# A change to a kernel

A Trainium2 kernel in Tile for eight cores. Each change is traced through the code before it is run; then its result is given, and at the end why.

## The inputs

From the reference program:

~~~python
D_MODEL = 1024
BATCH = 1
SEQ = 2048
DEPTH = 1
EXPAND = 2
D_INNER = EXPAND * D_MODEL
D_SB = D_INNER // 2
D_SSD = D_INNER - D_SB
SB_HEAD_DIM = 64
SB_HEADS = D_SB // SB_HEAD_DIM
SB_BLOCK = 128
SSD_HEAD_DIM = 64
SSD_HEADS = D_SSD // SSD_HEAD_DIM
SSD_GROUPS = 2
SSD_STATE = 128
SSD_CHUNK = 128
CONV_W = 4
CONV_DIM = D_SSD + 2 * SSD_GROUPS * SSD_STATE
D_IN_PROJ = 4 * D_SB + D_SSD + CONV_DIM + SSD_HEADS
EPS = 1e-6
kernel_name = "hymba_stickbreaking_ssd_layer"
_drawn_inputs = setup_float32
def setup_float32(seed: int = 0) -> dict:
    key = jax.random.key(0)
    ks = jax.random.split(key, 14)
    f32 = jnp.float32
    x = jax.random.normal(ks[0], (BATCH, SEQ, D_MODEL), f32)
    norm_w = 1.0 + 0.02 * jax.random.normal(ks[1], (DEPTH, D_MODEL), f32)
    w_in = jax.random.normal(ks[2], (DEPTH, D_MODEL, D_IN_PROJ), f32) * D_MODEL ** -0.5
    q_norm_w = 1.0 + 0.02 * jax.random.normal(ks[3], (DEPTH, SB_HEAD_DIM), f32)
    k_norm_w = 1.0 + 0.02 * jax.random.normal(ks[4], (DEPTH, SB_HEAD_DIM), f32)
    conv_w = jax.random.normal(ks[5], (DEPTH, CONV_W, CONV_DIM), f32) * CONV_W ** -0.5
    conv_b = 0.01 * jax.random.normal(ks[6], (DEPTH, CONV_DIM), f32)
    u = jax.random.uniform(ks[7], (DEPTH, SSD_HEADS), f32)
    dt0 = jnp.exp(u * (math.log(0.1) - math.log(0.001)) + math.log(0.001))
    dt_bias = dt0 + jnp.log(-jnp.expm1(-dt0))
    A_log = jnp.log(jax.random.uniform(ks[8], (DEPTH, SSD_HEADS), f32, minval=1.0, maxval=16.0))
    D_skip = 1.0 + 0.02 * jax.random.normal(ks[9], (DEPTH, SSD_HEADS), f32)
    sb_norm_w = 1.0 + 0.02 * jax.random.normal(ks[10], (DEPTH, D_SB), f32)
    ssd_norm_w = 1.0 + 0.02 * jax.random.normal(ks[11], (DEPTH, D_SSD), f32)
    w_out = jax.random.normal(ks[12], (DEPTH, D_INNER, D_MODEL), f32) * D_INNER ** -0.5
    return {"x": x, "norm_w": norm_w, "w_in": w_in, "q_norm_w": q_norm_w,
            "k_norm_w": k_norm_w, "conv_w": conv_w, "conv_b": conv_b,
            "dt_bias": dt_bias, "A_log": A_log, "D_skip": D_skip,
            "sb_norm_w": sb_norm_w, "ssd_norm_w": ssd_norm_w, "w_out": w_out}
def setup_float32(seed=0):
    import zlib
    import numpy as np
    out = dict(_drawn_inputs(seed))
    spreads = {}
    factors = {'q_norm_w': 8.0,
     'k_norm_w': 8.0,
     'conv_b': 7.279,
     'D_skip': 7.032,
     'sb_norm_w': 5.843,
     'ssd_norm_w': 5.686}
    for name, (base, spread) in spreads.items():
        noise = np.random.default_rng([zlib.crc32(name.encode()), seed]).standard_normal(out[name].shape)
        drawn = base * np.exp(spread * noise) if base else spread * noise
        out[name] = __import__('jax').numpy.asarray(drawn.astype(out[name].dtype))
    for name, factor in factors.items():
        out[name] = (out[name] * factor).astype(out[name].dtype)
    return out
def setup_inputs():
    return {k: jnp.asarray(v).astype(jnp.bfloat16) for k, v in setup_float32(0).items()}
~~~

## The kernel

This version passes the check below. Parts that the changes do not touch are left out, as marked.

~~~python
from concourse import bass, mybir
F32 = mybir.dt.float32
BF = mybir.dt.bfloat16
AF = mybir.ActivationFunctionType
ALU = mybir.AluOpType
AX = mybir.AxisListType
EPS = 1e-6
NEG = -29952.0
def input_shard_spec():
    return {}
def hi16(ap):
    names = " ".join("abcd"[i] for i in range(len(ap.shape) - 2))
    v = ap.bitcast(BF)
    return v.rearrange(f"p {names} (f two) -> p {names} f two", two=2)[..., 1]
def kernel(tc, ins, outs):
# ... lines 16 to 18 left out
    groups = [list(range(8))]
# ... lines 20 to 22 left out
    def after(inst, prev):
        tc.add_manual_dep(inst.ins, prev.ins.name, NoSync, reason="engine order")
    from itertools import cycle
    stream = cycle(range(4))
    from contextlib import ExitStack
    es = ExitStack()
    with es, nc.allow_non_contiguous_dma(reason="small parameter loads"):
        cst = es.enter_context(tc.tile_pool(name="cst", bufs=1))
        per = es.enter_context(tc.tile_pool(name="per", bufs=1))
        ps = es.enter_context(tc.tile_pool(name="ps", bufs=1, space=PS))
# ... lines 33 to 39 stand in the diff
        xo = st[:, 0]
        nc.sync.dma_start(out=xo[:, 0, :], in_=x[0, bass.ds(pid * 128, 128), :])
        nc.scalar.dma_start(out=xo[:, 1, :], in_=x[0, bass.ds(pid_act * 128 + 1024, 128), :])
        ident = cst.tile([128, 128], BF, name="ident")
        nc.gpsimd.memset(ident[:], 0.0)
        nc.gpsimd.affine_select(out=ident[:], in_=ident[:], compare_op=ALU.not_equal, fill=1.0, base=0, pattern=[[-1, 128]], channel_multiplier=1)
        mhalf = cst.tile([128, 8], F32, name="mhalf")
# ... lines 47 to 49 left out
        W1 = per.tile([128, 8, 386], BF, name="W1", tag="W1", bufs=1)
        W2 = per.tile([128, 8, 256], BF, name="W2", tag="W2", bufs=1)
        W3 = per.tile([128, 8, 192], BF, name="W3", tag="W3", bufs=1)
        grp4 = pid // 4 * 4
        def wload(dst, off):
            n = dst.shape[2]
# ... lines 56 to 61 left out
        for i, nm in enumerate(("dt_bias", "A_log", "D_skip")):
            nc.sync.dma_start(out=hp[:, i, :], in_=ins[nm][0:1, bass.ds(pid * 2, 2)].to_broadcast([128, 2]))
# ... lines 64 to 68 left out
        def rsq(dst, src, scale, n):
            a = nc.gpsimd.tensor_scalar(out=dst, in0=src, scalar1=scale, scalar2=EPS, op0=ALU.mult, op1=ALU.add)
            return a, nc.gpsimd.tensor_tensor(out=dst, in0=dst, in1=mhalf[:, 0:n], op=ALU.pow)
        def late_loads(behind):
            ld = []
            ld.append(wload(W3[:, :, 0:128], pid * 128 + 5120))
            ld.append(wload(W3[:, :, 128:160], pid * 32 + 6144))
            ld.append(wload(W3[:, :, 160:192], pid * 32 + 6400))
            for i, rows, off in ((0, slice(0, 128), pid * 128), (1, slice(0, 32), pid * 32 + 1024), (1, slice(32, 64), pid * 32 + 1280)):
# ... lines 78 to 86 left out
        hT = [per.tile([128, 8, 8, 128], BF, name=f"hT{p}", tag="big", bufs=2) for p in range(2)]
        hown = [st[:, 1, p, :].rearrange("p (k t) -> p k t", k=8) for p in range(2)]
        for p in range(2):
# ... lines 90 to 103 left out
            with tc.collective(replica_groups=groups, stream=next(stream), shared_outs=[hT[p][:]], sems=1) as cc:
                (rs,) = cc.sems
                inc = cc.remote_dma_broadcast_einops(hT[p][:].rearrange("p r k t -> p r (k t)"), st[:, 1, p, :], remote_sem=rs, repeat="R p f -> S p R f")
# ... lines 107 to 110 left out
        ones = cst.tile([128, 128], BF, name="ones")
# ... lines 112 to 115 left out
        after(nc.gpsimd.affine_select(out=ntri[:], in_=nones[:], compare_op=ALU.is_gt, fill=0.0, base=0, pattern=[[-1, 128]], channel_multiplier=1), pw)
# ... lines 117 to 119 left out
        after(nc.gpsimd.affine_select(out=sbmask[:], in_=zero[:], compare_op=ALU.is_gt, fill=NEG, base=0, pattern=[[1, 128]], channel_multiplier=-1), pw)
        sdmask = cst.tile([128, 128], BF, name="sdmask")
        after(nc.gpsimd.affine_select(out=sdmask[:], in_=zero[:], compare_op=ALU.is_ge, fill=NEG, base=0, pattern=[[1, 128]], channel_multiplier=-1), pw)
# ... lines 123 to 125 left out
        after(nc.gpsimd.affine_select(out=triuf[:], in_=onesf[:], compare_op=ALU.is_ge, fill=0.0, base=0, pattern=[[1, 128]], channel_multiplier=-1), pw)
# ... lines 127 to 136 left out
        def proj_qkv(T):
            acc = mmt("pqkv")
# ... lines 139 to 141 left out
            raw, sq = rs_[:, 0], rs_[:, 1]
# ... lines 143 to 145 left out
            nc.vector.tensor_tensor(out=dtr[:, T, :], in0=acc[:, 384:386], in1=hp[:, 0, :], op=ALU.add)
            nc.scalar.activation(sq.rearrange("p a b -> p (a b)"), rf, AF.Square)
            ss = cst.tile([128, 4], F32, name="ssq", tag="ssq", bufs=4)
            red = nc.vector.tensor_reduce(ss[:], sq, axis=AX.X, op=ALU.add)
            rq = cst.tile([128, 4], F32, name="rq", tag="rq", bufs=4)
            rsq(rq[:], ss[:], 1.0 / 64, 4)
            def scaled(nxt=None):
                qn = spp.tile([128, 4, 64], BF, name="qn", tag="qn", bufs=4)
                i = nc.vector.tensor_tensor(out=qn[:], in0=raw, in1=rq[:].unsqueeze(2).to_broadcast([128, 4, 64]), op=ALU.mult)
# ... lines 155 to 158 left out
        def turn_qk(T, qn):
            tq = mmt("tq", BF, tag="tp", bufs=1)
# ... lines 161 to 163 left out
            sl = slice(T * 128, T * 128 + 128)
            for h in range(2):
                hs = slice(64 * h, 64 * h + 64)
                nc.vector.tensor_scalar(out=qz[h][hs, sl], in0=tq[hs, 0:128], scalar1=wqk[hs, :], scalar2=None, op0=ALU.mult)
            nc.scalar.copy(kT[:, sl], tq[:, 128:256])
        xbc_t = per.tile([128, 3, 2048], BF, name="xbc", tag="xbc", bufs=1)
# ... lines 170 to 173 left out
        def late_constants(behind):
            after(nc.vector.tensor_copy(onwf[:], onw[:]), behind)
            for i, n in enumerate(NCH):
                after(nc.vector.tensor_copy(cwf[0:n, i, :], cw[0:n, i, :]), behind)
                dgs[i] = spp.tile([128, 4, 128], BF, name="dg", tag="dg", bufs=2)
                for t in range(4):
                    nc.vector.tensor_scalar(out=dgs[i][0:n, t, 0:n], in0=ident[0:n, 0:n], scalar1=cwf[0:n, i, t:t + 1], scalar2=None, op0=ALU.mult)
        U = {}
        NCH = (128, 64)
        conv_out = [xbc[0], None]
        def proj_xbc(i, q4):
# ... lines 185 to 192 stand in the diff
            u = spp.tile([128, 516], BF, name="U", tag="U", bufs=3)
            if q4 == 0:
                nc.vector.memset(u[0:n, 0:3], 0.0)
            else:
                nc.vector.tensor_copy(u[0:n, 0:3], U[i, q4 - 1][0:n, 512:515])
            (nc.scalar.copy if i else nc.vector.tensor_copy)(u[0:n, 3:515], acc[0:n, :])
            U[i, q4] = u
        def conv(i, q4):
            n = NCH[i]
            cv = mmt("cv")
            for t in range(4):
                nc.tensor.matmul(cv[0:n, :], lhsT=dgs[i][0:n, t, 0:n], rhs=U[i, q4][0:n, t:t + 512], start=(t == 0), stop=(t == 3))
            co = conv_out[i][:, 512 * q4:512 * q4 + 512]
            if i:
                nc.scalar.activation(co, cv[0:n, :], AF.Identity, bias=cwf[0:n, i, 4:5])
            else:
                nc.vector.tensor_scalar(out=co, in0=cv[0:n, :], scalar1=cwf[0:n, i, 4:5], scalar2=None, op0=ALU.add)
            if (i, q4) == (1, 3):
                share_bc()
        bcd = nc.dram_tensor("bc_all", [512, 2048], BF)
        def share_bc():
            with tc.collective(replica_groups=groups, stream=next(stream), shared_outs=[bcd[:, :]], sems=1) as cc:
                (rs,) = cc.sems
                inc = cc.remote_dma_broadcast_einops(bcd[:, :], conv_out[1], remote_sem=rs, repeat="R p f -> S (R p) f")
# ... lines 217 to 219 left out
                for r in range(4):
                    nc.sync.dma_start(out=xbc[1 + k][32 * r:32 * r + 32, :], in_=bv[bass.ds(grp4 + r, 1), k, :, :].rearrange("o p f -> (o p) f"))
        zh = per.tile([128, 16, 256], BF, name="zh", tag="st", bufs=1)
        def proj_z(T):
            acc = mmt("pz")
            for k in range(8):
# ... lines 226 to 231 stand in the diff
            for J in range(Q + 1):
# ... lines 233 to 238 stand in the diff
                        Et[Q, J, h] = per.tile([128, 2048], BF, name=f"E{Q}{J}{h}", tag="Eo", bufs=4)[:]
        DOFF = [0, 512, 896, 1152]
        def evw(Q, J, h, b):
            if J == Q:
                return Et[Q, J, h][:, DOFF[b]:DOFF[b] + 512 - 128 * b], 128 * b
            return Et[Q, J, h][:, 512 * b:512 * b + 512], 0
        G = {}
        Yd = {}
        class Step:
            def __init__(self, u, Q, j1, h):
                self.u, self.Q, self.j1, self.h = u, Q, j1, h
                self.diag = j1 >= 4 * Q
                self.offs = [max(0, 128 * (j - 4 * Q)) for j in (j1, j1 - 1)]
            def first(self):
                S = spp.tile([128, 1024], F32, name="S", tag="S", bufs=4)
                self.z, self.S = [], []
                at = 0
                Q, h = self.Q, self.h
                for a in range(2):
# ... lines 258 to 261 left out
                    if self.diag:
                        nc.tensor.matmul(z[:, 0:128], lhsT=ident[:], rhs=sbmask[:], start=False, stop=True, skip_group_check=True)
                    nc.scalar.activation(S[:, at:at + n], z[:, 0:n], AF.Softplus)
                    self.z.append(z)
                    self.S.append(S[:, at:at + n])
                    at += n
                self.out = None
                self.Y = [None, self.S[0]]
                if self.diag:
                    last = self.j1 % 4 == 1
                    if last:
                        self.Y[0] = Yd[Q, h]
                        self.Y[1] = self.grow(Yd[Q, h], self.S[0])
# ... lines 275 to 283 stand in the diff
                nc.gpsimd.tensor_copy(Y2[:, 0:128], S[:, 0:128])
                nc.gpsimd.tensor_tensor(out=Y2[:, 128:n], in0=Y, in1=S[:, 128:n], op=ALU.add)
                return Y2[:, 0:n]
            def second(self):
                for a in range(2):
                    z, S, Y = self.z[a], self.S[a], self.Y[a]
                    n = S.shape[1]
                    nc.tensor.matmul(z[:, 0:n], lhsT=ntri[:], rhs=hi16(S), start=False, stop=True, skip_group_check=True)
                    if Y is not None:
                        nc.tensor.matmul(z[:, n - Y.shape[1]:n], lhsT=nones[:], rhs=hi16(Y), start=False, stop=True, skip_group_check=True)
                    j = self.j1 - a
                    nc.vector.tensor_tensor(out=evw(self.Q, j // 4, self.h, j % 4)[0], in0=z[:, 0:n], in1=S, op=ALU.subtract)
# ... lines 296 to 303 stand in the diff
            else:
                nc.vector.tensor_tensor(out=G[Q][:, J - 1, :], in0=cs[:, 0:8], in1=G[Q][:, J, :], op=ALU.add)
        def gates(Q):
            z4 = zh[:, 4 * Q:4 * Q + 4, :]
            nc.scalar.activation(z4, z4, AF.Silu)
        def silu_xbc(i, hf):
# ... lines 310 to 316 stand in the diff
            with tc.collective(replica_groups=groups, stream=next(stream), shared_outs=[dst], sems=1) as cc:
                (rs,) = cc.sems
                inc = cc.remote_dma_broadcast_einops(dst, gsend[:], remote_sem=rs, rearrange="R p S f -> S p R f")
                cc.wait_inc(rs, inc, acquire=[dst])
        def send4(i, g, Q):
            tp = mmt("tg", BF, tag="tp", bufs=1)
            for a in range(4):
                nc.tensor.transpose(tp[:, a * 128:(a + 1) * 128], g[:, a, :], ident[:])
            gsend = lat.tile([128, 8, 64], BF, name="gs", tag="gs", bufs=2)
            nc.vector.tensor_copy(gsend[:].rearrange("p a b -> p (a b)"), tp[:, 0:512])
            exchange(i, Q, gsend)
        oacc, Gq = {}, {}
        def exp_g(Q):
            if Q > 0:
                Gq[Q] = cst.tile([128, 6, 2, 4], F32, name=f"G{Q}")
                nc.scalar.activation(Gq[Q][:, 0:2 * Q].rearrange("p a b c -> p (a b c)"), G[Q][:, 0:2 * Q, :].rearrange("p a b -> p (a b)"), AF.Exp, scale=-1.0)
        def exp_e(Q, J, h):
            E = Et[Q, J, h]
            nc.scalar.activation(E, E, AF.Exp)
        def pv(Q, J, half):
            o = mmt("o")
            ov = o[:].rearrange("p (i h d) -> p i h d", i=4, h=2)
            for i in range(4):
                for h in range(2):
                    bs = [b for b in half if J < Q or b <= i]
                    for n, b in enumerate(bs):
                        e, off = evw(Q, J, h, b)
                        nc.tensor.matmul(ov[:, i, h, :], lhsT=e[:, i * 128 - off:i * 128 - off + 128], rhs=v[:, 4 * J + b, 64 * h:64 * h + 64],
                                         start=(n == 0), stop=(n == len(bs) - 1))
            if J == Q:
                oacc[Q] = lat.tile([128, 4, 2, 64], F32, name="oacc", tag="oacc", bufs=2)
                nc.vector.tensor_copy(oacc[Q][:], ov)
            else:
                acc = oacc[Q]
# ... lines 351 to 357 stand in the diff
                for half in ((2, 3), (0, 1)):
                    r.append((0.6, lambda J=J, half=half: pv(Q, J, half)))
            return r
        def attn_end(Q):
            g = lat.tile([128, 4, 128], BF, name="gsb", tag="gb", bufs=1)
            nc.vector.tensor_tensor(out=g[:], in0=oacc[Q][:].rearrange("p i h d -> p i (h d)"), in1=zh[:, 4 * Q:4 * Q + 4, 0:128], op=ALU.mult)
            return lambda: send4(0, g, Q)
        dts = per.tile([128, 32], F32, name="dts")
        ab = cst.tile([128, 2], F32, name="ab")
        dtb = dts[:].rearrange("p (a b) -> p a b", b=2)
        dA = lat.tile([128, 16, 2], F32, name="dA")
        dAh = lat.tile([128, 32], BF, name="dAh")
        dAl = lat.tile([128, 32], BF, name="dAl")
        acs = lat.tile([128, 32], F32, name="acs")
        ea = lat.tile([128, 16, 2], F32, name="ea")
        de = lat.tile([128, 16, 2], F32, name="de")
        dec = lat.tile([128, 16, 2], F32, name="dec")
        diagD = cst.tile([128, 128], BF, name="diagD")
        state = lat.tile([128, 128], F32, name="state")
        fl = lambda t: t[:].rearrange("p a b -> p (a b)")
        nab = cst.tile([128, 2], F32, name="nab")
        def ssd_da():
            nc.vector.tensor_tensor(out=dA[:], in0=dtb, in1=nab[:].unsqueeze(1).to_broadcast([128, 16, 2]), op=ALU.mult)
            nc.vector.tensor_copy(dAh[:], fl(dA))
            nc.vector.tensor_tensor(out=dAl[:], in0=fl(dA), in1=dAh[:], op=ALU.subtract)
        def ssd_setup():
            a1 = mmt("a1", tag="cs", bufs=1)
            nc.tensor.matmul(a1[:, 0:32], lhsT=triuf[:], rhs=fl(dA), start=True, stop=True)
            a2 = mmt("a2")
            nc.tensor.matmul(a2[:, 0:32], lhsT=onesf[:], rhs=fl(dA), start=True, stop=True)
            nc.vector.tensor_copy(acs[:], a1[:, 0:32])
            dd = lat.tile([128, 32], F32, name="dd")
            nc.vector.tensor_tensor(out=dd[:], in0=a2[:, 0:32], in1=acs[:], op=ALU.subtract)
            nc.scalar.activation(fl(de), dd[:], AF.Exp)
            nc.scalar.activation(fl(ea), acs[:], AF.Exp)
            nc.scalar.activation(fl(dec), a2[:, 0:32], AF.Exp)
# ... lines 394 to 400 stand in the diff
            c2 = 2 * p2
            if p2 % 4 == 0:
                La.append(per.tile([128, 4, 2, 2, 128], BF, name=f"L{p2 // 4}", tag=("W1", "L1")[p2 // 4], bufs=1))
            ar = mmt("ar")
            for a in range(4):
                ch = c2 * 2 + a
                sl = ar[:, a * 128:(a + 1) * 128]
                nc.tensor.matmul(sl, lhsT=dAh[:, ch:ch + 1].to_broadcast([128, 128]), rhs=triu[:], start=True, stop=False)
                nc.tensor.matmul(sl, lhsT=dAl[:, ch:ch + 1].to_broadcast([128, 128]), rhs=triu[:], start=False, stop=False)
                nc.tensor.matmul(sl, lhsT=ident[:], rhs=sdmask[:], start=False, stop=True)
            seg = k2("seg", [128, 4, 128])
            nc.vector.tensor_tensor(out=seg[:], in0=ar[:].rearrange("p (a t) -> p a t", a=4), in1=acs[:, c2 * 2:c2 * 2 + 4].unsqueeze(2).to_broadcast([128, 4, 128]), op=ALU.subtract)
            Lt[p2] = La[p2 // 4][:, p2 % 4], seg
        def ssd_exp(p2):
            L, seg = Lt[p2]
            nc.scalar.activation(L.rearrange("p c h t -> p (c h t)"), seg[:].rearrange("p a t -> p (a t)"), AF.Exp)
        def ssd_a(p2):
            cb = mmt("cb")
            for a in range(2):
                cs = slice((2 * p2 + a) * 128, (2 * p2 + a) * 128 + 128)
# ... lines 421 to 427 stand in the diff
                cs = slice((2 * p2 + a) * 128, (2 * p2 + a) * 128 + 128)
                nc.tensor.transpose(tp[:, a * 128:a * 128 + 128], xbc[0][:, cs], ident[:])
                nc.tensor.transpose(tp[:, 256 + a * 128:384 + a * 128], xbc[1][:, cs], ident[:])
            dt2 = dtb[:, 2 * p2:2 * p2 + 2, :].rearrange("p a b -> p (a b)").unsqueeze(2).to_broadcast([128, 4, 64])
            de2 = de[:, 2 * p2:2 * p2 + 2, :].rearrange("p a b -> p (a b)").unsqueeze(2).to_broadcast([128, 4, 64])
# ... lines 433 to 439 stand in the diff
        gss = {}
        stbs = {}
        def ssd_s(p2):
            wt, xdt, bt, xde = wts[p2]
            st = mmt("st", tag="cs", bufs=1)
# ... lines 445 to 459 stand in the diff
            yd, yo = yy[:, 0:256], yy[:, 256:512]
            for a in range(2):
                c = 2 * p2 + a
                cs = slice(c * 128, c * 128 + 128)
                y = yd[:, a * 128:a * 128 + 128]
                nc.tensor.matmul(y, lhsT=xbc[0][:, cs], rhs=diagD[:], start=True, stop=True)
                for h in range(2):
                    nc.tensor.matmul(y[:, 64 * h:64 * h + 64], lhsT=wt[:, a, h, :], rhs=xdt[:, 2 * a + h, :], start=False, stop=True, skip_group_check=True)
                nc.tensor.matmul(yo[:, a * 128:a * 128 + 128], lhsT=xbc[2][:, cs], rhs=stbs[c][:], start=True, stop=True)
            c2 = 2 * p2
            y1 = k2("y1", [128, 4, 64])
            y1f = y1[:].rearrange("p a d -> p (a d)")
            nc.vector.tensor_tensor(out=y1[:], in0=yo.rearrange("p (a d) -> p a d", d=64), in1=ea[:, c2:c2 + 2, :].rearrange("p a b -> p (a b)").unsqueeze(2).to_broadcast([128, 4, 64]), op=ALU.mult)
            nc.vector.tensor_tensor(out=y1f, in0=yd, in1=y1f, op=ALU.add)
            Q, half = divmod(p2, 2)
            if half == 0:
                gss[Q] = lat.tile([128, 4, 128], BF, name="gssd", tag="g", bufs=2)
            g = gss[Q][:, 2 * half:2 * half + 2, :]
            nc.gpsimd.tensor_tensor(out=g, in0=y1f.rearrange("p (a b) -> p a b", a=2), in1=zh[:, c2:c2 + 2, 128:256], op=ALU.mult)
        wo = [None, None]
        xrs = [None]
        def load_wo():
            xr = per.tile([128, 2, 1024], BF, name="xr", tag="W2", bufs=1)
            xrs[0] = xr
            for Q, (p, q) in PAIR.items():
                nc.sync.dma_start(out=xr[64 * q:64 * q + 64, p, :], in_=x[0, bass.ds(pid * 64 + Q * 512, 64), :])
            for i in range(2):
                wo[i] = per.tile([128, 8, 1024], BF, name=f"wo{i}", tag="big", bufs=2)
# ... lines 488 to 490 left out
        def scale_wo(m):
            w = wo[m // 8][:, m % 8, :]
            if m >= 8:
                nc.scalar.activation(w, w, AF.Copy, scale=onwf[:, m:m + 1])
            else:
                nc.vector.tensor_scalar(out=w, in0=w, scalar1=onwf[:, m:m + 1], scalar2=None, op0=ALU.mult)
        def squares(src):
            sq = k2("sqg", [128, src.shape[1], src.shape[2] * (src.shape[3] if len(src.shape) > 3 else 1)], BF)
            dst = sq[:] if len(src.shape) == 3 else sq[:].rearrange("p s (q t) -> p s q t", q=2)
            nc.vector.tensor_tensor(out=dst, in0=src, in1=src, op=ALU.mult)
            return sq
        def rnorm(sq, hs, name):
            sp = mmt("ssg", tag="cs", bufs=1)
            for s in range(8):
                nc.tensor.matmul(sp[hs, 0:1], lhsT=sq[:, s, :], rhs=ones[:, 0:1], start=(s == 0), stop=(s == 7))
            r = cst.tile([128, 1], F32, name=name)
            nc.vector.tensor_copy(r[hs, :], sp[hs, 0:1])
# ... lines 508 to 514 stand in the diff
                ns = NS[n]
# ... lines 516 to 526 stand in the diff
            if not shared:
                e3 = per.tile([128, 12, 1024], BF, name="ofull", tag="e3", bufs=1)
                shared[1] = e3[:, 0:8, :]
                shared[0, 0] = e3[:, 8:12, :].rearrange("p a (b f) -> p (a b) f", b=2)
                shared[0, 512] = per.tile([128, 8, 512], BF, name="ofull2", tag="xbc", bufs=1)[:]
            p, q0 = PAIR[Qs[0]]
            ofull = shared[1][:, :, ns] if p else shared[0, ns.start]
            P = slice(64 * q0, 64 * q0 + 64 * len(Qs))
            dst = ofull[P]
            with tc.collective(replica_groups=groups, stream=next(stream), shared_outs=[dst], sems=1) as cc:
                (rs,) = cc.sems
                inc = cc.remote_dma_broadcast_einops(dst, ob[P, ns], remote_sem=rs, repeat="R p f -> S p R f")
                cc.wait_inc(rs, inc, acquire=[dst])
            for Q in Qs:
                hs = slice(64 * PAIR[Q][1], 64 * PAIR[Q][1] + 64)
                nc.sync.dma_start(out=out[0, Q * 512:Q * 512 + 512, ns].rearrange("(s t) d -> t s d", t=64), in_=ofull[hs])
        shared = {}
        NS = [slice(0, 512), slice(512, 1024)]
        ALL = slice(0, 128)
        def half_ssd(p):
            t = per.tile([128, 1024], F32, name=f"ot{p}", tag=("W3", "L1")[p], bufs=1)
# ... lines 548 to 557 stand in the diff
        def pull(budget):
            credit[0] += budget
            while fill and credit[0] > 0:
                c, f = fill.pop(0)
                f()
                credit[0] -= c
            credit[0] = min(credit[0], 0.0)
        def drain():
            while fill:
                fill.pop(0)[1]()
            credit[0] = 0.0
        sc_wait = []
        def scale_next(red=None):
            if sc_wait:
                T, f = sc_wait.pop(0)
                tq_wait.append((T, f(red)))
        def qkv_piece(T):
            f, red = proj_qkv(T)
            scale_next(red)
            if T == 6:
                late_constants(red)
            sc_wait.append((T, f))
            if len(tq_wait) > 2:
                turn_qk(*tq_wait.pop(0))
        def turn_next():
            if not tq_wait:
                scale_next()
            if tq_wait:
                turn_qk(*tq_wait.pop(0))
        def xbc_piece(i, q4):
            proj_xbc(i, q4)
            if cv_wait:
# ... lines 590 to 597 stand in the diff
                for h in range(2):
                    steps.append(Step(u0[0], Q, j1, h))
                    u0[0] += 1
# ... lines 601 to 607 stand in the diff
                if pend:
                    carry(*pend)
                    pend = None
# ... lines 611 to 618 stand in the diff
                pull(1.15 if J == Q else 1.8)
        with tc.manual_schedule(engines={mybir.EngineType.PE, mybir.EngineType.Activation}):
            def turns(T1):
                while tq_wait and tq_wait[0][0] <= T1:
                    turn_next()
            def do(c, f):
# ... lines 625 to 665 stand in the diff
                    ssd_seg(p2)
                for p2 in range(2 - 2 * J, 4 - 2 * J):
                    ssd_exp(p2)
                    pull(0.5)
            for p2 in range(6, 8):
                ssd_seg(p2)
# ... lines 672 to 715 stand in the diff
            def hd(p):
                ts[p], later_[1, p] = half_ssd(p)
            def alloc_ob():
                ob_[0] = per.tile([128, 2, 1024], BF, name="obs", tag="W1", bufs=1)
            def hq(Q):
                later_[0, Q] = half_sb_q(Q, ts[1], ob_[0][:, 1, :])
            def hb():
                later_[0, 4] = half_sb(0, ts[0])
            gates(2)
            gates(3)
            exp_g(3)
            nxt = lambda l, k: [l.pop(0) for _ in range(min(k, len(l)))]
# ... lines 728 to 734 stand in the diff
            do(0.3, lambda: ends[2]())
            for m in range(8):
                scale_wo(m)
            for J in (2, 1, 0):
# ... lines 739 to 745 stand in the diff
                    do(0.0, alloc_ob)
                    do(2.2, hb)
                    do(2.1, lambda: later_[0, 4]())
            do(0.0, lambda: ends.update({3: attn_end(3)}))
# ... lines 750 to 766 stand in the diff
~~~

## The check

Each version is built for the chip and then run in the instruction-level simulator with its race detector on. The run must end, and the outputs must be finite and agree with the reference within bounds. A version can fail by a data race, a semaphore race, a deadlock, NaN or inf, wrong values, a read of memory that it has not written, or a refusal by the build. The simulator fills memory that was never written with NaN and refuses most reads of bytes that still belong to an earlier tile. Tile gives a tile its slot at its first write; tiles of one tag take their slots in the order in which the code first writes them, while other ready work may be reordered; a deadlock over slots is found when the kernel is built.

## Change 1, to the kernel above

~~~diff
--- before.py
+++ after.py
@@ -33,7 +33,7 @@
         spp = es.enter_context(tc.tile_pool(name="spp", bufs=1))
         lat = spp
         def k2(name, shape, dt=F32):
-            return spp.tile(shape, dt, name=name, tag="k2", bufs=7)
+            return spp.tile(shape, dt, name=name, tag="k2", bufs=6)
         def mmt(name, dt=F32, tag="mm", bufs=2):
             return ps.tile([128, 512 if dt == F32 else 1024], dt, name=name, tag=tag, bufs=bufs)
         st = per.tile([128, 2, 2, 1024], BF, name="st", tag="st", bufs=1)
@@ -185,8 +185,7 @@
             n = NCH[i]
             if q4 == 0:
                 if i == 1:
-                    bc = per.tile([128, 2048], BF, name="bc", tag="e3", bufs=1)
-                    conv_out[1] = bc[0:64, :]
+                    conv_out[1] = e3a[0:64, 0, :]
             acc = mmt("pc")
             for k in range(8):
                 nc.tensor.matmul(acc[0:n, :], lhsT=W3[:, k, i * 128:i * 128 + n], rhs=hT[q4 // 2][:, 4 * (q4 % 2):4 * (q4 % 2) + 4, k, :], start=(k == 0), stop=(k == 7))
@@ -226,6 +225,7 @@
                 nc.tensor.matmul(acc[:, 0:256], lhsT=h_tile(T, k), rhs=W2[:, k, :], start=(k == 0), stop=(k == 7))
             (nc.scalar.copy if T >= 10 else nc.vector.tensor_copy)(zh[:, T, :], acc[:, 0:256])
         Et = {}
+        e3a = per.tile([128, 6, 2048], BF, name="e3a", tag="e3", bufs=1)
         def alloc_e(Q):
             if Q == 3:
                 e3 = per.tile([128, 6, 2048], BF, name="e3", tag="e3", bufs=1)
@@ -233,6 +233,8 @@
                 for h in range(2):
                     if J == Q:
                         Et[Q, J, h] = per.tile([128, 1280], BF, name=f"E{Q}{J}{h}", tag="Ed", bufs=4)[:]
+                    elif Q == 1:
+                        Et[Q, J, h] = e3a[:, 2 + h, :]
                     elif Q == 3:
                         Et[Q, J, h] = e3[:, 2 * J + h, :]
                     else:
@@ -275,9 +277,7 @@
                     if not last or Q > 0:
                         self.out = Yd[Q, h] = self.grow(self.Y[1], self.S[1])
                 elif self.j1 > 1:
-                    Y = k2("Y", [128, 512])
-                    nc.gpsimd.tensor_tensor(out=Y[:], in0=self.S[0], in1=self.S[1], op=ALU.add)
-                    self.out = Y[:]
+                    self.out = self.S
             def grow(self, Y, S):
                 n = S.shape[1]
                 Y2 = k2("Y", [128, 512])
@@ -296,8 +296,10 @@
         def carry(Q, J, Ys):
             cs = mmt("cs", tag="cs", bufs=1)
             for h in range(2):
+                src = Ys[h] if isinstance(Ys[h], list) else [Ys[h]]
                 for i in range(4):
-                    nc.tensor.matmul(cs[:, h * 4 + i:h * 4 + i + 1], lhsT=hi16(Ys[h][:, i * 128:(i + 1) * 128]), rhs=ones[:, 0:1], start=True, stop=True)
+                    for n, y in enumerate(src):
+                        nc.tensor.matmul(cs[:, h * 4 + i:h * 4 + i + 1], lhsT=hi16(y[:, i * 128:(i + 1) * 128]), rhs=ones[:, 0:1], start=(n == 0), stop=(n == len(src) - 1))
             if J == 2 * Q:
                 G[Q] = cst.tile([128, 6, 8], F32, name=f"R{Q}")
                 nc.vector.tensor_copy(G[Q][:, J - 1, :], cs[:, 0:8])
@@ -310,7 +312,7 @@
             xb = xbc[i][:, 1024 * hf:1024 * hf + 1024]
             nc.scalar.activation(xb, xb, AF.Silu)
         grecv = [[lat.tile([128, 8, 2, 64], BF, name=f"gr{i}{p}") for p in range(2)] for i in range(2)]
-        PAIR = {0: (0, 0), 2: (0, 1), 3: (1, 0), 1: (1, 1)}
+        PAIR = {1: (0, 0), 2: (0, 1), 3: (1, 0), 0: (1, 1)}
         def exchange(i, Q, gsend):
             p, q = PAIR[Q]
             dst = grecv[i][p][:, :, q, :]
@@ -351,7 +353,7 @@
                 tmp = k2("otmp", [128, 4, 2, 64])
                 gb = Gq[Q][:, 2 * J + half[0] // 2, :, :].rearrange("p h i -> p i h").unsqueeze(3).to_broadcast([128, 4, 2, 64])
                 nc.vector.tensor_tensor(out=tmp[:], in0=ov, in1=gb, op=ALU.mult)
-                (nc.vector if Q == 1 else nc.gpsimd).tensor_tensor(out=acc[:], in0=acc[:], in1=tmp[:], op=ALU.add)
+                nc.gpsimd.tensor_tensor(out=acc[:], in0=acc[:], in1=tmp[:], op=ALU.add)
         def pv_list(Q):
             r = [(0.9, lambda: pv(Q, Q, (0, 1, 2, 3)))]
             for J in range(Q - 1, -1, -1):
@@ -394,7 +396,7 @@
             for h in range(2):
                 hsl = slice(64 * h, 64 * h + 64)
                 nc.vector.tensor_scalar(out=diagD[:, hsl], in0=ident[:, hsl], scalar1=hp[:, 2, h:h + 1], scalar2=None, op0=ALU.mult)
-            nc.vector.memset(state[:], 0.0)
+            nc.gpsimd.memset(state[:], 0.0)
         Lt, wts, xds = {}, {}, {}
         La = [per.tile([128, 4, 2, 2, 128], BF, name=f"L{i}", tag=f"W{1 + 2 * i}", bufs=1) for i in range(0)]
         def ssd_seg(p2):
@@ -421,7 +423,7 @@
                 nc.tensor.matmul(cb[:, a * 128:a * 128 + 128], lhsT=xbc[1][:, cs], rhs=xbc[2][:, cs], start=True, stop=True)
             wt = lat.tile([128, 2, 2, 128], BF, name="wt", tag="wt", bufs=3)
             cbs = lat.tile([128, 2, 128], BF, name="cbs", tag="cbs", bufs=1)
-            nc.scalar.copy(cbs[:].rearrange("p c t -> p (c t)"), cb[:, 0:256])
+            (nc.scalar.copy if p2 < 5 else nc.vector.tensor_copy)(cbs[:].rearrange("p c t -> p (c t)"), cb[:, 0:256])
             nc.vector.tensor_tensor(out=wt[:], in0=cbs[:].unsqueeze(2).to_broadcast([128, 2, 2, 128]), in1=Lt[p2][0], op=ALU.mult)
             tp = mmt("tx", BF, tag="tp", bufs=1)
             for a in range(2):
@@ -433,7 +435,7 @@
             xdt = lat.tile([128, 4, 64], BF, name="xdt", tag="xdt", bufs=3)
             nc.vector.tensor_tensor(out=xdt[:], in0=tp[:, 0:256].rearrange("p (h d) -> p h d", d=64), in1=dt2, op=ALU.mult)
             bt = lat.tile([128, 256], BF, name="bt", tag="bt", bufs=2)
-            nc.scalar.copy(bt[:], tp[:, 256:512])
+            (nc.scalar.copy if p2 < 5 else nc.vector.tensor_copy)(bt[:], tp[:, 256:512])
             xde = lat.tile([128, 4, 64], BF, name="xde", tag="xde", bufs=2)
             nc.gpsimd.tensor_tensor(out=xde[:], in0=xdt[:], in1=de2, op=ALU.mult)
             wts[p2] = wt, xdt, bt, xde
@@ -445,15 +447,21 @@
             for a in range(2):
                 if 2 * p2 + a < 15:
                     nc.tensor.matmul(st[:, a * 128:a * 128 + 128], lhsT=bt[:, a * 128:a * 128 + 128], rhs=xde[:, 2 * a:2 * a + 2, :].rearrange("p h d -> p (h d)"), start=True, stop=True)
+            sts = lat.tile([128, 2, 128], F32, name="sts", tag="sts", bufs=1)
+            cp = nc.scalar.copy if p2 < 4 else nc.vector.tensor_copy
+            if p2 < 7:
+                cp(sts[:].rearrange("p a b -> p (a b)"), st[:, 0:256])
+            else:
+                cp(sts[:, 0, :], st[:, 0:128])
             for a in range(2):
                 c = 2 * p2 + a
                 stb = lat.tile([128, 128], BF, name="stb", tag="stb", bufs=6)
-                nc.vector.tensor_copy(stb[:], state[:])
+                nc.gpsimd.tensor_copy(stb[:], state[:])
                 stbs[c] = stb
                 if c < 15:
-                    for h in range(2):
-                        hsl = slice(64 * h, 64 * h + 64)
-                        nc.vector.scalar_tensor_tensor(out=state[:, hsl], in0=state[:, hsl], scalar=dec[:, c, h:h + 1], in1=st[:, a * 128 + 64 * h:a * 128 + 64 * h + 64], op0=ALU.mult, op1=ALU.add)
+                    s2 = state[:].rearrange("p (h d) -> p h d", h=2)
+                    nc.gpsimd.tensor_tensor(out=s2, in0=s2, in1=dec[:, c, :].unsqueeze(2).to_broadcast([128, 2, 64]), op=ALU.mult)
+                    nc.gpsimd.tensor_tensor(out=state[:], in0=state[:], in1=sts[:, a, :], op=ALU.add)
         def ssd_b(p2):
             wt, xdt, bt, xde = wts[p2]
             yy = mmt("yy")
@@ -508,7 +516,7 @@
             nc.gpsimd.tensor_scalar(out=r[hs, :], in0=r[hs, :], scalar1=1.0 / 1024, scalar2=EPS, op0=ALU.mult, op1=ALU.add)
             nc.gpsimd.tensor_tensor(out=r[hs, :], in0=r[hs, :], in1=mhalf[hs, 0:1], op=ALU.pow)
             return r
-        def half(i, g, hs, base, out, name, done=None):
+        def half(i, g, hs, base, out, name, done=None, hurry=False):
             sq = squares(g)
             rr = []
             def piece(n):
@@ -516,11 +524,13 @@
                 op = mmt("op", tag="mm", bufs=2)
                 for s in range(8):
                     nc.tensor.matmul(op[hs, :], lhsT=g[:, s], rhs=wo[i][:, s, ns], start=(s == 0), stop=(s == 7))
-                if n == 0:
+                if n == 0 and not rr:
                     rr.append(rnorm(sq, hs, name))
                 nc.vector.scalar_tensor_tensor(out=out[hs, ns], in0=op[hs, :], scalar=rr[0][hs, :], in1=base[hs, ns], op0=ALU.mult, op1=ALU.add)
                 if done:
                     done(ns)
+            if hurry:
+                rr.append(rnorm(sq, hs, name))
             piece(0)
             return lambda: piece(1)
         def share(ob, Qs, ns):
@@ -548,10 +558,10 @@
             return t, half(1, grecv[1][p][:], ALL, xrs[0][:, p, :], t, f"rd{p}")
         def half_sb(p, t):
             ob = ob_[0][:, p, :]
-            return half(0, grecv[0][p][:], ALL, t, ob, f"rb{p}", lambda ns: share(ob, (0, 2), ns))
+            return half(0, grecv[0][p][:], ALL, t, ob, f"rb{p}", lambda ns: share(ob, (1, 2), ns))
         def half_sb_q(Q, t, ob):
             p, q = PAIR[Q]
-            return half(0, grecv[0][p][:, :, q, :], slice(64 * q, 64 * q + 64), t, ob, f"rq{Q}", lambda ns: share(ob, (Q,), ns))
+            return half(0, grecv[0][p][:, :, q, :], slice(64 * q, 64 * q + 64), t, ob, f"rq{Q}", lambda ns: share(ob, (Q,), ns), Q == 0)
         fill = []
         credit = [0.0]
         tq_wait, cv_wait = [], []
@@ -590,8 +600,7 @@
                 fill.insert(0, (1.05, lambda c=cv_wait.pop(0): conv(*c)))
             cv_wait.append((i, q4))
         u0 = [0]
-        STEP = 1.9
-        def attend(Q):
+        def attend(Q, step):
             alloc_e(Q)
             steps = []
             for j1 in range(4 * Q + 3, 0, -2):
@@ -601,7 +610,7 @@
             steps[0].first()
             pend = None
             for u, sp in enumerate(steps):
-                pull(STEP)
+                pull(step)
                 if u + 1 < len(steps):
                     steps[u + 1].first()
                 sp.second()
@@ -611,8 +620,9 @@
                 J = sp.j1 // 2
                 if sp.h == 1 and 0 < J <= 2 * Q:
                     pend = (Q, J, [steps[u - 1].out, sp.out])
-            if pend:
-                carry(*pend)
+                    if not sp.diag:
+                        carry(*pend)
+                        pend = None
         def exps(Q, J):
             for h in range(2):
                 exp_e(Q, J, h)
@@ -625,41 +635,39 @@
                 fill.append((c, f))
             nc.scalar.activation(ab[:], hp[:, 1, :], AF.Exp)
             nc.vector.tensor_scalar(out=nab[:], in0=ab[:], scalar1=-1.0, scalar2=None, op0=ALU.mult)
-            for T in range(7):
+            for T in range(11):
                 qkv_piece(T)
-            for T in range(7, 11):
+            xb = [(2.1, lambda c=(i, q4): xbc_piece(*c)) for i in (1, 0) for q4 in range(4)]
+            for T in range(11, 16):
                 do(1.7, lambda T=T: qkv_piece(T))
-            attend(0)
-            drain()
-            xb = [(2.1, lambda c=(i, q4): xbc_piece(*c)) for i in (1, 0) for q4 in range(4)]
-            for T in range(11, 15):
-                qkv_piece(T)
-            fill += xb[0:2]
-            drain()
+            fill += xb[0:3]
+            attend(1, 1.9)
             turns(11)
-            do(1.7, lambda: qkv_piece(15))
-            fill += xb[2:5]
+            fill += xb[3:5]
             for T in range(8):
                 do(1.06, lambda T=T: proj_z(T))
                 if T < 4:
                     do(0.15, turn_next)
-            attend(2)
+            attend(2, 1.9)
             while tq_wait or sc_wait:
                 fill.pop(0)[1]()
             nc.scalar.activation(dts[:], dtr[:].rearrange("p a b -> p (a b)"), AF.Softplus)
             ssd_da()
             fill += xb[5:]
             do(1.05, lambda: conv(*cv_wait.pop(0)))
-            exps(0, 0)
-            exps(2, 2)
-            ssd_setup()
+            exp_g(1)
             exp_g(2)
             ends = {}
-            pvs = [(0.9, lambda: pv(0, 0, (0, 1, 2, 3)))] + pv_list(2)
+            p1, p2_ = pv_list(1), pv_list(2)
+            exps(1, 1)
+            exps(1, 0)
+            ssd_setup()
+            fill[0:0] = p1[:1]
+            fill[2:2] = p1[1:2]
+            fill[4:4] = p1[2:3]
             for p2 in range(2):
                 ssd_seg(p2)
-            fill[0:0] = [pvs.pop(0)]
-            fill.insert(2, pvs.pop(0))
+            exps(2, 2)
             for J in (1, 0):
                 exps(2, J)
                 for p2 in range(4 - 2 * J, 6 - 2 * J):
@@ -672,44 +680,46 @@
             for p2 in range(4, 8):
                 ssd_exp(p2)
                 pull(0.5)
-            drain()
             zs = [(1.06, lambda T=T: proj_z(T)) for T in range(8, 16)]
-            fill += [pvs.pop(0), pvs.pop(0), zs.pop(0), pvs.pop(0), zs.pop(0), pvs.pop(0), zs.pop(0)]
+            for a in range(5):
+                fill += [p2_[a], zs.pop(0)] if a < 3 else [p2_[a]]
             for Q in range(2):
                 gates(Q)
                 pull(0.9)
             for hf in range(2):
                 for i in (1, 2, 0):
+                    if i == 0 and cv_wait:
+                        while cv_wait:
+                            fill.pop(0)[1]()
                     silu_xbc(i, hf)
                     pull(0.9)
+            drain()
             order = []
             for p2 in range(9):
                 if p2 < 8:
                     order.append((0.55, lambda p2=p2: ssd_a(p2)))
                 if p2 > 0:
-                    order.append((0.15, lambda p2=p2: ssd_s(p2 - 1)))
+                    order.append((0.25, lambda p2=p2: ssd_s(p2 - 1)))
                 if p2 > 1:
                     order.append((0.6, lambda p2=p2: ssd_b(p2 - 2)))
             order.append((0.6, lambda: ssd_b(7)))
-            sends = [(0.3, lambda Q=Q: send4(1, gss[Q], Q)) for Q in range(4)]
-            do(0.0, lambda: ends.update({0: attn_end(0)}))
-            fill += zs[:3]
-            zs = zs[3:]
-            do(0.3, lambda: ends[0]())
+            sends = {Q: (0.3, lambda Q=Q: send4(1, gss[Q], Q)) for Q in range(4)}
+            ends[1] = attn_end(1)
+            fill += zs[:2]
+            do(0.3, lambda: ends[1]())
+            zs = zs[2:]
             for a in range(17):
                 fill.append(order.pop(0))
                 if zs and a % 2 == 0:
                     fill.append(zs.pop(0))
                     if not zs:
                         do(0.0, load_wo)
-                if a == 9:
-                    fill.append(sends.pop(0))
-            do(0.5, lambda: scale_wo(8))
-            do(0.5, lambda: scale_wo(9))
-            fill.append(sends.pop(0))
-            for m in range(10, 16):
-                do(0.5, lambda m=m: scale_wo(m))
-            attend(3)
+                if a == 10:
+                    fill.append(sends[0])
+                if a > 8:
+                    do(0.1, lambda m=a - 1: scale_wo(m))
+            fill.append(sends[1])
+            attend(3, 0.95)
             drain()
             pvs = pv_list(3)
             ts, ob_, later_ = {}, {}, {}
@@ -728,7 +738,7 @@
             fill += nxt(order, 4)
             do(0.0, lambda: ends.update({2: attn_end(2)}))
             fill += nxt(order, 2)
-            fill.append(sends.pop(0))
+            fill.append(sends[2])
             fill += nxt(order, 1)
             exps(3, 3)
             do(*pvs.pop(0))
@@ -739,7 +749,7 @@
                 exps(3, J)
                 fill += nxt(pvs, 2)
                 if J == 2:
-                    fill.append(sends.pop(0))
+                    fill.append(sends[3])
                     do(2.2, lambda: hd(0))
                     do(2.1, lambda: later_[1, 0]())
                 elif J == 1:
@@ -750,17 +760,13 @@
             do(2.2, lambda: hd(1))
             do(2.1, lambda: later_[1, 1]())
             do(0.3, lambda: ends[3]())
-            do(4.0, lambda: 0)
-            do(2.2, lambda: hq(3))
-            do(2.1, lambda: later_[0, 3]())
-            attend(1)
-            exp_g(1)
-            pvs = pv_list(1)
-            exps(1, 1)
-            fill.insert(0, pvs.pop(0))
-            exps(1, 0)
-            fill[0:0] = pvs
+            attend(0, 1.9)
+            exps(0, 0)
             drain()
-            attn_end(1)()
-            hq(1)
-            later_[0, 1]()
+            pv(0, 0, (0, 1, 2, 3))
+            e0 = attn_end(0)
+            hq(3)
+            e0()
+            later_[0, 3]()
+            hq(0)
+            later_[0, 0]()
~~~

### Trace

1. The hunks in order.
 - `k2` goes from 7 slots to 6.
 - `bc` is replaced by `e3a[0:64, 0, :]`; `e3a` is [128, 6, 2048] BF, tag "e3".
 - `alloc_e(1)` places the off-diagonal E(1,0,h) in `e3a[:, 2 + h, :]`.
 - Non-diagonal steps hand `self.S` (a list) to `carry`, which accumulates two matmuls per column of PSUM tag "cs".
 - `PAIR` swaps 0 and 1; `share` is called with `(1, 2)`.
 - The `oacc` add is always on gpsimd.
 - `state` moves to gpsimd; `st` is evacuated into a new SBUF tile `sts`.
 - `cbs` and `bt` copies switch engine by `p2`.
 - `half` gains `hurry`.
 - `attend` takes a step, and `carry` is called at once for non-diagonal steps.
 - The order becomes Q = 1, 2, 3, 0.

2. Tag "e3", one slot. Tiles in order of first write: `e3a` (conv writes rows 0:64 of plane 0, or E(1,0,h) writes planes 2 and 3), then `e3` in `attend(3)`, then `ofull`. `e3a` is created before `attend`, and `proj_xbc` reads the name as a closure at call time, after line 228 has run. `e3a` is released after `share_bc`'s send, the E(1,0) exponentials and pv(1,0,·). Those pv pieces enter `fill` before the `drain()` that precedes `order`, hence before `attend(3)`. `e3` then waits only on earlier work. The slot was already sized 6 x 2048 x 2 bytes, since `e3` had that size; `ofull` is 12 x 1024 x 2, the same 24576 bytes.

3. Does E(1,0,h) leave unwritten bytes that `exp_e` reads? Off-diagonal J=0 has b = 0..3, each writing 512 columns, so 2048 are filled. Diagonal tiles "Ed" have 4 slots: E(1,1,h) takes two, E(2,2,h) two, E(3,3,h) two, E(0,0,h) two. E(3,3) needs E(1,1) released: pv(1,1) ran before. E(0,0) takes the slots of E(2,2), whose pv(2,2) is in `p2_`, ahead of `attend(3)`. "Eo" has 4 slots: only Q=2 with J=0,1 and h=0,1, four in all. No reuse arises there.

4. Is the carry legal? Q=1 has j1 = 7, 5, 3, 1. Diagonal: j1 = 7, 5. Pair (j1=5, J=2, `0 < 2 <= 2`) gives `pend`; j1=7 has J=3 > 2. For j1=5, `last` (5%4==1) with Q>0, so `out = Yd = grow`. J=2=2Q: G[1][:, 1] is first written. Next, j1=3, J=1: non-diagonal, `self.out = self.S`, a list, since j1 > 1. At j1=3, h=1, `pend` is set and carried at once. The earlier `pend` must have been carried by then; the printed fragment `if pend: carry(*pend); pend = None` runs after each `second()` and before the new assignment, so J=2 is carried in the following trip (j1=3, h=0). The order J=2 then J=1 holds.
 G[1][:, 0] = cs + G[1][:, 1]. For Q=1, `exp_g` reads `G[1][:, 0:2]`, both written. For Q=2: J=4..1 writes indices 3..0; `exp_g` reads 0:4.

5. Does the final flush matter? The removed `if pend: carry` after the loop served a last pending pair. For Q ≥ 1 the last two steps have j1=1, J=0, and the preceding J=1 is non-diagonal, carried at once. For Q=0, j1 = 3, 1: J=1 > 0, and J=0; none is pending. Nothing is lost.

6. In `carry`, per column the start/stop pair is n=0 start, n=1 stop, issued consecutively. By the Trainium skill's PSUM page, `first_mm` clears bits over the bank, not data; the next column's start comes only after the previous column's stop. The second matmul of column i finds its own bit set and adds. `hi16(y[:, ...])`: y is a slice of a [128, 1024] F32 tile, an AP with `bitcast`, the same form as `hi16(S)` in `second`. For `self.S`, n = 512 each when non-diagonal. Sum of truncated halves versus truncated sum is the same order of precision.

7. S has 4 slots. Step u's S is held until carry. With h=0 at u-1 and h=1 at u, carry at u runs after `steps[u+1].first()` allocates a third S, live: u-1, u, u+1: three of four. PE order: `first(u+1)` matmuls, `second(u)`, carry(u). Then `first(u+2)` takes the fourth and `first(u+3)` needs u-1's slot, released by carry(u) earlier. No cycle shows.

8. k2 with 6 slots. Diagonal `grow` tiles are long-lived: j1=4Q+3 has Y2 per head, then at j1=4Q+1 further ones. Line 270-283 partly hidden, but `last` makes `Y[1]=grow(Yd, S0)`, `out=grow(Y[1], S1)`. Per head: the first diagonal step makes one, `Yd[Q,h]`. Sequence over heads: A0, A1, B0, C0, B1, C1: six. A0 is last read in second of step 2, C0 by carry. Before pull, at most these six in flight, plus fill tiles (such as y1 and otmp). The seventh allocation waits for A0, released after second(u=2); it is allocated after A0..C0 and `steps[3].first()` precedes `sp.second()` for u=2 on PE. Do `first` of step 3 PE instructions depend on B1/C1? Only its z matmuls and S activation; the grow is on gpsimd. A fill tile between first(2) and first(3) moves: A0, A1, B0, C0, f, B1 then C1 needs A0's slot. C1's readers are in carry, after second(2), so PE does not block. Gpsimd waits; second(2) needs only B0, A0. A second fill tile would make B1 wait on A0; B1 is read in second(3), after second(2). A third or more needs PE readers only of later items. Released in program order, the chain stays forward.

9. In `attend(1)` and `attend(2)`, fill holds qkv, xbc, z pieces: no k2 use except hidden lines. In `attend(3)` fill holds ssd with y1. `ssd_seg` makes seg two per J and pvs make otmp. At p2 in 6..7 then 4..7 exps: seg for p2 = 4..7 can be live together. Printed loops: for p2 0,1 seg; J=1: exps(2,1), seg(2,3), exp(0,1) with pulls; J=0: seg(4,5), exp(2,3); then seg(6,7), exp(4..7). Live peak: seg 0,1,2,3 = 4, plus otmp from pulled pieces.

10. Could an otmp sit in the cycle? otmp is first written by DVE from `o` and `gb`, read by gpsimd; nothing of it waits on a later seg. A seg waits, when all six k2 slots are held, for one of them: with at most four segs live, that is released by an earlier exp. Forward again.

11. Does `exp_g(1)` precede pv(1,0,·)? It is called before `p1` enters `fill`. `p1` has three pieces, inserted at 0, 2, 4. `fill[2:2]` with fewer entries appends; order keeps. `attn_end(1)` is executed directly after `drain()`, so `oacc[1]` is complete. It reads `zh[:, 4:8, 0:128]`, after `gates(1)`.

12. `oacc` has 2 slots: order oacc[1], oacc[2], oacc[3], oacc[0]. oacc[3] needs oacc[1] read by attn_end(1): done. oacc[0] needs oacc[2], read by attn_end(2): done earlier. "gb" has one slot; g for 1, 2, 3, 0. `e0 = attn_end(0)` is written after `ends[3]()` ran, by the `drain()` at the latest.

13. xbc and cv_wait: xb[5:] and conv enter `fill`; before `silu_xbc(0, ·)` the loop pops `fill` until `cv_wait` empties. Does silu of xbc[1], xbc[2] follow `share_bc`? conv(1,3) comes when xbc_piece after (1,3) inserts it; that is fill entry xb[4] = (0,0), run within `attend(2)` or the `while`. Conv(1,3) is at fill index 0 next. But could conv(0,3) never be in fill? The last `xbc_piece(0,3)` leaves (0,3) in `cv_wait`; the explicit `do(1.05, lambda: conv(*cv_wait.pop(0)))` follows xb[5:].

14. A timing of `cv_wait` inserts: `fill.insert(0, (…, lambda c=cv_wait.pop(0): …))` pops `cv_wait` at insertion. So conv(0,2) may sit in `fill` while `cv_wait` holds only (0,3); the loop pops in order, conv(0,2) first, then the later conv entry empties it. If `cv_wait` is empty early, conv(0,3) was already run. With the hf=0 check first, both are covered.

15. hT "big" slots: `wo` takes them after proj_z ends; `load_wo` is appended when `zs` empties. `zs` after 3 and 2 has 3 left; emitted at a = 0, 2, 4, `load_wo` follows at a=4. `scale_wo(a-1)` for a = 9..16 gives m = 8..15, after it. W2 is free then too.
 The send at a=10: sends[0] needs `gss[0]`, both halves from ssd_b(0) and ssd_b(1). `order` runs a0, a1, s0, a2, s1, b0, a3, s2, b1, a4, s3: index 8 is b1. Fine. sends[1] is after index 16: b2 index 11, b3 index 14. Fine. "g" with 2 slots: gss[2] first written by b4 at index 17, after sends[1] is appended. Sound.

16. stb has 6 slots; ssd_s(p2) writes two, ssd_b two behind: live p2-1..p2, at most 4 to 6. `state`, `dec`, `sts` are SBUF, so gpsimd touches no PSUM, as the Trainium skill's PSUM page requires. `sts[:, 1]` is unwritten at p2=7, and c=15 skips it. st[:, 0:256] at p2<7 is fully written.

17. PAIR: 1:(0,0), 2:(0,1), 3:(1,0), 0:(1,1). `half_sb(0)` covers Q=1, 2; both are sent before `hb`. `hd(0)` needs sends[1], sends[2]; `hd(1)` needs sends[3] and sends[0]: all issued. `share(ob, (1, 2))`: `PAIR[1]` = (0,0), q0=0, P = 0:128. hq(0): P 64:128 of p=1. xr uses PAIR. `hurry` calls `rnorm` before `piece`, PSUM tag "cs", one allocation, then `not rr` skips the repeat; `piece(1)` reads `rr[0]`.

18. End: `attend(0, 1.9)`, with fill pulling hd(1), shares and send. "Ed" E(0,0) waits on pv(2,2): done. S and k2 tiles: Q=0, j1=3 then 1, `last` and Q=0, so out is None for j1=1. k2 tiles from `squares` ("sqg", bf16 [128, 8, 128], 2048 bytes) lie among them; their reader `rnorm` follows on PE in the same piece. `exps(0,0)` precedes pv, and the diagonal 1280 columns are all written. `zh` silu from gates(0) is done. `hq(3)` needs `ends[3]`, run from `fill` before the `drain()` ends.

19. Forecast. `G[0]` is never used by pv(0,0). Space grows by `sts`, 1024 bytes, against 2048 freed by `k2`. The riskiest new access is the one-slot `e3` tag, where `e3` follows `e3a`; the `drain()` before `order` puts every `e3a` reader ahead. The hidden lines of `ssd_s` and the schedule leave some doubt, but the printed lines point to a run that ends with right values.

Verdict before the run: it passes the check (chance of passing: 77 in 100).

### Result

The version passed the check.

## Why change 1 passed

A near version deadlocked:

~~~text
concourse.bass_interp.DeadlockException: Deadlock detected!
Tile wo1_2033 (needed by I-2034, InstDMACopy from kernel.py::495) is waiting for a slot of tag 'big' of pool 'per' (bufs=2); all of that tag's slots are held by hT0_140, hT1_141.
Tile E200_879 (needed by I-1226, InstTensorTensor from kernel.py::293) is waiting for a slot of tag 'Eo' of pool 'per' (bufs=4); all of that tag's slots are held by E100_544, E101_545, E210_881, E211_882.
Tile z_1231 (needed by I-1232, InstMatmult from kernel.py::261) is waiting for a slot of tag 'z0' of pool 'ps' (bufs=2); all of that tag's slots are held by z_1179, z_1182.
[cut]
~~~

From that version to this one (the hunks that bear on the fault; 6 others are left out):

~~~diff
--- before.py
+++ after.py
@@ -186,6 +186,5 @@
             if q4 == 0:
                 if i == 1:
-                    bc = per.tile([128, 2048], BF, name="bc", tag="e3", bufs=1)
-                    conv_out[1] = bc[0:64, :]
+                    conv_out[1] = e3a[0:64, 0, :]
             acc = mmt("pc")
             for k in range(8):
@@ -227,4 +226,5 @@
             (nc.scalar.copy if T >= 10 else nc.vector.tensor_copy)(zh[:, T, :], acc[:, 0:256])
         Et = {}
+        e3a = per.tile([128, 6, 2048], BF, name="e3a", tag="e3", bufs=1)
         def alloc_e(Q):
             if Q == 3:
@@ -234,4 +234,6 @@
                     if J == Q:
                         Et[Q, J, h] = per.tile([128, 1280], BF, name=f"E{Q}{J}{h}", tag="Ed", bufs=4)[:]
+                    elif Q == 1:
+                        Et[Q, J, h] = e3a[:, 2 + h, :]
                     elif Q == 3:
                         Et[Q, J, h] = e3[:, 2 * J + h, :]
~~~

The easiest place to break was where E(1,0,0) and E(1,0,1) live. `attend(1, 1.9)` writes them. Their readers, `exps(1, 0)` and the later pieces of `p1`, are written only after `attend(2, 1.9)`, and PE and Activation run in written order under `manual_schedule`.

`attend(2)` first-writes E(2,1,0) and E(2,1,1), then E(2,0,0) and E(2,0,1): all four slots of "Eo". In the near version E(1,0,h) fell to the `else` branch with tag "Eo". Its message says E200_879 waits for "Eo", held by E100_544, E101_545, E210_881 and E211_882. E100 and E101 are freed only by work queued behind the blocked steps. The waits for z_1231 and for wo1_2033 (on hT0, hT1) are likely consequences.

`elif Q == 1: Et[Q, J, h] = e3a[:, 2 + h, :]` removes that claim. Tag "e3" has one slot, and `bc` lived there until `share_bc`, during `attend(1)` and `attend(2)`. So both uses became planes of a single tile: `conv_out[1] = e3a[0:64, 0, :]` and planes 2 and 3. The next tile, `e3`, is first written in `attend(3, 0.95)`, after the `drain()`, by which the E(1,0) readers have left `fill`. That a tile takes its slot at its first write comes from the section on the check; that a tile with readers still to run keeps its slot is what the message's list of holders shows.

On a chip. No chip run of this version is shown, and a pass in the simulator leaves that open.

The trace in hindsight. The forecast was right. Step 3 decided it, with "only Q=2 with J=0,1 and h=0,1, four in all"; step 2 supplied the one-slot "e3" order and the `drain()`.

Step 16 is false in "ssd_b two behind" and loose in "at most 4 to 6": `order` places `ssd_b(p2 - 2)` directly after `ssd_s(p2 - 1)`, so it is one behind `ssd_s`, and counted in written order four `stb` tiles are live at most, the tail included. Step 10 is false in "that is released by an earlier exp": the k2 tile whose slot it takes can be an `otmp`, released by the gpsimd add.

Step 8 is false in "partly hidden": lines 270 to 283, `grow` included, stand in the kernel text and the diff. Step 19 is false in "The hidden lines of `ssd_s` and the schedule": the diff prints the lines of both that the kernel text omits. Step 9 did lean on left-out lines, those inside the qkv pieces that `fill` holds; the pass settles that six k2 slots suffice in this build and simulation.

To carry over. When a reordering makes one block's tiles outlive the start of the next, count per tag the tiles still unread against those the next block first-writes. If the spare tag has one slot and both uses are live together, check that they are views of one tile.
